# A change to a kernel

A Trainium2 kernel in raw Bass. Each change is traced through the code before it is run; then its result is given, and at the end why.

## The inputs

From the reference program:

~~~python
D_MODEL = 1024
BATCH = 1
SEQ = 256
DEPTH = 1
HEAD_DIM = 64
N_NSA_HEADS = 8
N_NSA_KV = 2
NSA_REP = N_NSA_HEADS // N_NSA_KV
N_FOX_HEADS = 4
N_SB_HEADS = 4
D_NSA = N_NSA_HEADS * HEAD_DIM
D_FOX = N_FOX_HEADS * HEAD_DIM
D_SB = N_SB_HEADS * HEAD_DIM
D_MIX = D_NSA + D_FOX + D_SB
N_NSA_BRANCH = 3
CMP_LEN = 32
CMP_STRIDE = 16
CMP_HIDDEN = 128
SEL_LEN = 64
SEL_TOPK = 16
WINDOW = 512
Q_BLOCK = 128
N_EXPERTS = 32
TOP_K = 4
D_EXPERT = D_MODEL
SWIGLU_LIMIT = 7.0
SWIGLU_ALPHA = 1.702
MOE_BLOCK = 256
DEEPNORM_ALPHA = (2 * DEPTH) ** 0.25
DEEPNORM_BETA = (8 * DEPTH) ** -0.25
LN_EPS = 1e-5
RMS_EPS = 1e-6
NEG_INF = -1e30
FORGET_BIAS_INIT = 3.0
COL_NSA_Q = D_NSA
COL_NSA_KV = N_NSA_BRANCH * 2 * N_NSA_KV * HEAD_DIM
COL_NSA_GATE = N_NSA_BRANCH * N_NSA_HEADS
COL_FOX_QKV = 3 * D_FOX
COL_FOX_F = N_FOX_HEADS
COL_SB_QKV = 3 * D_SB
OFF_NSA_KV = COL_NSA_Q
OFF_NSA_GATE = OFF_NSA_KV + COL_NSA_KV
OFF_FOX_QKV = OFF_NSA_GATE + COL_NSA_GATE
F32 = jnp.float32
~~~

The reference program's inputs, by name, type and shape:

~~~text
x: float32 [1, 256, 1024]
w_in: float32 [1, 1024, 2844]
b_in: float32 [1, 2844]
cmp_pos_k: float32 [1, 32, 64]
cmp_pos_v: float32 [1, 32, 64]
cmp_w1_k: float32 [1, 2048, 128]
cmp_w2_k: float32 [1, 128, 64]
cmp_w1_v: float32 [1, 2048, 128]
cmp_w2_v: float32 [1, 128, 64]
g_out: float32 [1, 1024]
w_out: float32 [1, 1024, 1024]
ln1_g: float32 [1, 1024]
ln1_b: float32 [1, 1024]
router_w: float32 [1, 1024, 32]
router_b: float32 [1, 32]
w_gate_up: float32 [1, 32, 1024, 2048]
b_gate_up: float32 [1, 32, 2048]
w_down: float32 [1, 32, 1024, 1024]
b_down: float32 [1, 32, 1024]
ln2_g: float32 [1, 1024]
ln2_b: float32 [1, 1024]
~~~

## The kernel

This version passes the check below. Parts that the changes do not touch are left out, as marked.

~~~python
from contextlib import ExitStack
import concourse.bass as bass
from concourse import mybir
ALU = mybir.AluOpType
ACT = mybir.ActivationFunctionType
AX = mybir.AxisListType
F32 = mybir.dt.float32
BF16 = mybir.dt.bfloat16
U32 = mybir.dt.uint32
I32 = mybir.dt.int32
P = 128
TOKENS = 256
TB = TOKENS // P
D = 1024
KT = D // P
DH = 64
CMP_LEN, CMP_STRIDE, CMP_BLOCKS = 32, 16, 16
N_EXPERTS = 32
TOP_K = 4
PAIRS = N_EXPERTS // 2
IN_ORDER = 3
# ... lines 22 to 24 left out
EXPERTS_PADDED = N_EXPERTS + 2
GU_CHUNKS = 4
DN_CHUNKS = 4
assert KT == 2 * GU_CHUNKS == 2 * DN_CHUNKS
ALPHA = 2.0 ** 0.25
# ... lines 30 to 33 left out
NOT_ROUTED = -4096.0
# ... lines 35 to 42 left out
def hybrid_layer(nc, x, w_in, b_in, pos_k, pos_v, w1_k, w2_k, w1_v, w2_v, g_out, w_out, ln1_g, ln1_b,
                 router_w, router_b, w_gu, b_gu, w_dn, b_dn, ln2_g, ln2_b, out):
    with ExitStack() as ctx:
        def sb(name, cols, dt=F32):
            return ctx.enter_context(nc.sbuf_tensor(name, [P, cols], dt))
# ... lines 48 to 69 left out
            def take(cols, **shape):
                a = region[:, at[0]:at[0] + cols]
                at[0] += cols
                if shape:
                    names = " ".join(shape)
                    a = a.rearrange(f"p ({names}) -> p {names}", **shape)
                return a
            return take
        X = sb("X", TB * D)
        x_sb = X[:, :].rearrange("p (b d) -> p b d", b=TB)
# ... lines 80 to 83 left out
        take = carver(S2[:, :])
        x1T = take(KT * TOKENS, k=KT, t=TOKENS)
# ... lines 86 to 89 left out
        rw = take(KT * N_EXPERTS, k=KT, e=N_EXPERTS)
        take = carver(S2[:, KT * TOKENS:])
# ... lines 92 to 94 left out
        take = carver(S2[:, :])
# ... lines 96 to 99 left out
        actT = take(512, c=4, s=P)
        ysb = take(1024, n=2, d=512)
# ... lines 102 to 109 left out
        CT = take(TB * P, b=TB, t=P)
        oh = take(TB * P, b=TB, s=P)
        sel = take(2 * SLOTS, e=2, s=SLOTS)
# ... lines 113 to 123 stand in the diff
        pidx = take(SLOTS)
        posm = take(EXPERTS_PADDED * TB, e=EXPERTS_PADDED, b=TB)
        wts = take(EXPERTS_PADDED * TB, e=EXPERTS_PADDED, b=TB)
        lg = take(TB * N_EXPERTS, b=TB, e=N_EXPERTS)
        msk = take(TB * N_EXPERTS, b=TB, e=N_EXPERTS)
# ... lines 129 to 131 left out
        rb = take(N_EXPERTS)
# ... lines 133 to 136 left out
        curx = take(2)
        xw = take(2)
        ecnt = take(2)
# ... lines 140 to 145 stand in the diff
        take = carver(reg_b)
        QUARTER = GU // GU_CHUNKS
        qn = take(4 * TOKENS, r=4, t=TOKENS)
# ... lines 149 to 153 left out
        take = carver(reg_b[:, QUARTER:])
# ... lines 155 to 164 left out
        take = carver(reg_b[:, QUARTER:QUARTER + 4096])
# ... lines 166 to 168 left out
        take = carver(reg_b[:, QUARTER + 4096:QUARTER + 4096 + 4 * 288])
# ... lines 170 to 172 left out
        take = carver(reg_b[:, kv2_at:QUARTER])
# ... lines 174 to 177 left out
        take = carver(S2[:, 5888:])
# ... lines 179 to 187 left out
        take = carver(reg_a[:, 0:GU // 2])
# ... lines 189 to 192 left out
        sp = [take(768) for _ in range(2)]
# ... lines 194 to 199 left out
        lgT = S2[:, 6400:6656].rearrange("p (b t) -> p b t", b=TB)
        take = take_b
# ... lines 202 to 217 left out
        PB = [ctx.enter_context(nc.psum_tensor(f"PB{i}", [P, 512], F32)) for i in range(8)]
# ... lines 219 to 227 left out
        s_gul = [[sem(f"s_gul{e}{c}") for c in range(GU_CHUNKS)] for e in range(2)]
        s_dnl = [[sem(f"s_dnl{e}{c}") for c in range(DN_CHUNKS)] for e in range(2)]
# ... lines 230 to 254 left out
        NU = len(units)
        NSA = 8
        op_order = [(0, b, h) for b in range(TB) for h in range(2)] + \
# ... lines 258 to 263 stand in the diff
        def need(eng, what):
            n, v = ready[what]
            eng.wait_ge(s[n], v)
        def chain(eng, name):
            n = [0]
            def link(ins):
                n[0] += 1
                ins.then_inc(s[name], 1)
                eng.wait_ge(s[name], n[0])
            return link
        @block.sync
        def _(sp_):
            sp = sp_
            sp.dma_start(x_sb, x[0].rearrange("(b p) d -> p b d", p=P)).then_inc(s["x_in"], 16)
# ... lines 278 to 288 left out
            def load_gu(i, par, c):
                kk = KT // GU_CHUNKS
                src = gu_v[2 * i + par] if isinstance(i, int) else gu_v[bass.ds(2 * i + par, 1)].rearrange("e p h m n -> (e p) h m n")
                sp.dma_start(gu_slot[par][:, kk * c:kk * c + kk, :], src[:, c // 2, 2 * (c % 2):2 * (c % 2) + 2, :]).then_inc(s_gul[par][c], 16)
# ... lines 293 to 296 left out
            def count_extra_blocks(e):
                n = sp.value_load(nx[0:1, e:e + 1] if isinstance(e, int) else nx[0:1, bass.ds(e, 1)], min_val=0, max_val=MAX_EXTRA)
                sp.reg_add(xcount, xcount, n)
# ... lines 300 to 313 left out
            for t, src in ((lng, ln1_g), (lnb, ln1_b)):
                sp.dma_start(t, src[0:1, :].broadcast_to([P, D])).then_inc(s["ln_ld"], 16)
# ... lines 316 to 332 left out
            sp.wait_ge(s["nx_ok"], 1)
            def next_gu(i, par):
                for c in range(GU_CHUNKS):
                    xc = use_by_extra_blocks(c)
                    sp.wait_ge(s["guc"], i * (2 * GU_CHUNKS) + (par * GU_CHUNKS + c + 1))
                    sp.wait_ge(s["xguc"], xc)
                    load_gu(i + 1, par, c)
            def next_dn(i, par):
                for c in range(DN_CHUNKS):
                    xc = use_by_extra_blocks(c)
                    sp.wait_ge(s["dn_used"], i * (2 * DN_CHUNKS) + (par * DN_CHUNKS + c + 1))
                    sp.wait_ge(s["xdnc"], xc)
                    load_dn(i + par, 1 - par, c)
            with sp.Fori(0, PAIRS - 1 - IN_ORDER) as i:
                for par in range(2):
# ... lines 348 to 358 stand in the diff
            sp.wait_ge(s["xguc"], use_by_extra_blocks(GU_CHUNKS - 1))
            for t, src in ((fg, ln2_g), (fb, ln2_b)):
                sp.dma_start(t, src[0:1, :].broadcast_to([P, D])).then_inc(s["ln2_ld"], 16)
# ... lines 362 to 367 left out
        @block.gpsimd
        def _(pool):
            link = chain(pool, "p_self")
# ... lines 371 to 376 stand in the diff
                        pattern=[[-1, P]], channel_multiplier=1))
            sel_op(out=causal[:, P:384], in_=causal[:, P:384], compare_op=ALU.is_ge, fill=MASKED, base=P,
                   pattern=[[-1, 256]], channel_multiplier=1).then_inc(s["tables"], 1)
            pool.iota(dist[:, 0:P], [[1, P]], base=0, channel_multiplier=-1,
                      allow_small_or_imprecise_dtypes=True).then_inc(s["tables"], 1)
            pool.iota(dist[:, P:384], [[1, 256]], base=-P, channel_multiplier=-1,
# ... lines 383 to 386 left out
            sel_op(out=le_ones[:, 0:P], in_=le_ones[:, 0:P], compare_op=ALU.is_ge, fill=0.0, base=0,
                   pattern=[[1, P]], channel_multiplier=-1).then_inc(s["tables"], 1)
            link(pool.memset(neg_ge, -1.0))
            sel_op(out=neg_ge, in_=neg_ge, compare_op=ALU.is_ge, fill=0.0, base=0,
                   pattern=[[-1, P]], channel_multiplier=1).then_inc(s["tables"], 1)
# ... lines 392 to 394 left out
            pool.tensor_scalar(pidx[32:64, :], pidx[32:64, :], -32.0, None, ALU.add).then_inc(s["tables"], 1)
            pool.wait_ge(s["tables"], 7)
            link(pool.memset(avail, 1.0))
            sel_op(out=avail[:, 0:1], in_=avail[:, 0:1], compare_op=ALU.is_ge, fill=0.0, base=-(CMP_LEN - 1),
                   pattern=[[0, 1]], channel_multiplier=1).then_inc(s["tables"], 1)
# ... lines 400 to 402 left out
            sel_op(out=before[:, 0:P], in_=before[:, 0:P], compare_op=ALU.is_ge, fill=0.0, base=-1,
                   pattern=[[1, P]], channel_multiplier=-1).then_inc(s["tables"], 1)
# ... lines 405 to 407 left out
            link(sel_op(out=vmask, in_=vmask, compare_op=ALU.is_ge, fill=0.0, base=0, pattern=[[-16, 8]],
                        channel_multiplier=1))
            sel_op(out=vmask, in_=vmask, compare_op=ALU.is_ge, fill=0.0, base=15, pattern=[[16, 8]],
                   channel_multiplier=-1).then_inc(s["masks"], 1)
            pool.memset(kcz, 0.0).then_inc(s["masks"], 1)
            link(pool.memset(cm, 0.0))
            sel_op(out=cm, in_=cm, compare_op=ALU.is_ge, fill=MASKED, base=-(CMP_LEN - 1),
                   pattern=[[P, TB], [-CMP_STRIDE, 16]], channel_multiplier=1).then_inc(s["masks"], 1)
            pool.wait_ge(s["proj"], NL)
            for t, base, fill in ((strict_add, 0.0, MASKED), (strict_01, 1.0, 0.0)):
                link(pool.memset(t, base))
                link(sel_op(out=first_keys(t), in_=first_keys(t), compare_op=ALU.is_ge, fill=fill, base=-1,
                            pattern=[[0, 2], [1, 256]], channel_multiplier=-1))
                sel_op(out=last_keys(t), in_=last_keys(t), compare_op=ALU.is_ge, fill=fill, base=-1,
                       pattern=[[0, 2], [1, P]], channel_multiplier=-1).then_inc(s["masks"], 1)
            for j in range(2):
# ... lines 424 to 426 left out
                pool.tensor_tensor(zm[j], zc[j], strict_add, ALU.add).then_inc(s["zmk"], 1)
# ... lines 428 to 440 left out
        def _(act):
# ... lines 442 to 482 left out
            act.activation(gs, gs, ACT.Exp, scale=-1.0).then_inc(s["g_exp"], 1)
# ... lines 484 to 486 left out
            act.activation(PcT, PB[4][:, 0:256], ACT.Copy).then_inc(s["csc"], 1)
# ... lines 488 to 496 left out
            def pta(u):
# ... lines 498 to 500 left out
                act.activation(PT[u % 2][:, 0:384], PB[4][:, 0:384], ACT.Copy).then_inc(s["pta"], 1)
            def squares(i):
                kind, r = o_order[i]
                last = {"nsa": 2 * r + 2, "fox": 9 + r, "sb": NU + 1 + r}[kind]
                act.wait_ge(s["pv"], last)
                ps = PB[6 + i % 2][:, 0:256]
                g = {"nsa": 0, "fox": 1, "sb": 2}[kind]
                first = r == 0
# ... lines 509 to 511 left out
                act.activation(oT[:, i, :], ps, ACT.Copy, scale=cols[:, G_OUT_COL + i:G_OUT_COL + i + 1]).then_inc(s["oscaled"], 1)
            for t in range(NSA + 3):
                if t < NSA:
                    exps(t)
                if t == 1:
                    act.wait_ge(s["pct"], 1)
                    act.activation(PcT, PB[5][:, 0:256], ACT.Copy).then_inc(s["pct_sb"], 1)
# ... lines 519 to 531 left out
            act.activation(y[:, 1, :], x_sb[:, 1, :], ACT.Copy, scale=ALPHA).then_inc(s["xa"], 1)
# ... lines 533 to 552 left out
            act.dma_start(bgu[32:32 + N_EXPERTS, 0:D], b_gu[0][:, D:2 * D]).then_inc(s["bgu_ld"], 16)
            for b in range(TB):
                for h in range(2):
                    act.wait_ge(s["x1t"], 2 * b + h + 1)
                    act.activation(x1T[:, 4 * h:4 * h + 4, P * b:P * b + P],
# ... lines 558 to 564 stand in the diff
                act.dma_start(ysb[32 * r:32 * r + 32, h, :], b_dn[0][:, 512 * h:512 * h + 512]).then_inc(s["bdn_ld"], 16)
            for b in range(TB):
                act.wait_ge(s["ract"], b + 1)
                act.activation(lg[:, b, :], lg[:, b, :], ACT.Exp).then_inc(s["rsum"], 1)
            def slots_to_sbuf(h, bank, n):
                act.wait_ge(s["ga"], n)
                act.activation(xg[:, 4 * h:4 * h + 4, :].rearrange("p k s -> p (k s)"), PB[bank][:, :], ACT.Copy)\
# ... lines 572 to 576 left out
            def extra_slots():
# ... lines 578 to 580 left out
                act.activation(xrows, PB[4][:, 0:256], ACT.Copy).then_inc(s["xgs"], 1)
                act.wait_ge(s["xgt"], xc)
                act.activation(yx[:, 0:KT * XSLOTS], PB[4][:, 256:512], ACT.Copy).then_inc(s["xxg"], 1)
# ... lines 584 to 594 left out
            def extra_outputs():
                act.wait_ge(s["xdnc"], act.snap(act.snap(xcount, min_val=0, max_val=96) * 4 + DN_CHUNKS, min_val=1, max_val=4 * 97))
                act.activation(yx, PB[6][:, :], ACT.Copy).then_inc(s["xyd"], 1)
# ... lines 598 to 600 left out
            def act_columns(bank, n):
                act.wait_ge(s["at"], n)
                act.activation(actT[:, :, :].rearrange("p c s -> p (c s)"), PB[bank][:, :], ACT.Copy)\
                   .then_inc(s["actT"], 1)
            def combine_weights(n):
                act.wait_ge(s["ct"], n)
                act.wait_ge(s["comb"], n)
                act.activation(CT[:, :, :].rearrange("p b t -> p (b t)"), PB[6][:, 0:256], ACT.Copy)\
                   .then_inc(s["ct_sb"], 1)
            def expert_output(e, n):
                act.wait_ge(s["dn_used"], n * DN_CHUNKS)
                act.activation(ysb[64 * e:64 * e + 64, 1, :], PB[7][64:128, :], ACT.Copy).then_inc(s["ysb_ok"], 1)
            def extra_blocks(t):
                n = act.value_load(nx[0:1, t:t + 1] if isinstance(t, int) else nx[0:1, bass.ds(t, 1)], min_val=0,
                                   max_val=MAX_EXTRA)
                with act.If(n > 0):
                    with act.Fori(0, n):
                        extra_slots()
                        extra_sigmoid()
                        extra_act_copy()
# ... lines 621 to 634 stand in the diff
                act_columns(5, 2 * i + 2)
                slots_to_sbuf(1, 4, 2 * i + 4)
                expert_output(1, 2 * i + 2)
                sigmoid(2 * i + 3)
# ... lines 639 to 658 stand in the diff
            def every_fourth(a, m):
                return a.rearrange("p (q m) -> p m q", m=4)[:, m, :]
            def mm(o, l, r, start, stop):
                return mm_(o, l, r, start=start, stop=stop, skip_group_check=True)
            pe.wait_ge(s["cst"], 1)
            for n in (4, 4, 1):
                mm(PB[7][:, 0:P * n], ident, ident.unsqueeze(1).broadcast_to([P, n, P]), True, True)
            pe.wait_ge(s["x_in"], 16)
            for b4 in range(4):
                for k in (2 * b4, 2 * b4 + 1):
                    for b in range(TB):
                        ins = tr(PB[b4][:, (k % 2) * 256 + P * b:(k % 2) * 256 + P * b + P],
                                 x_sb[:, b, P * k:P * k + P], ident)
                ins.then_inc(s["xt_ps"], 1)
            pe.wait_ge(s["rows_ld"], 16 * 8)
            tr(PB[7][:, 0:N_ROWS], rows[0:N_ROWS, :], ident[0:N_ROWS, 0:N_ROWS]).then_inc(s["rows_ps"], 1)
            pe.wait_ge(s["xt_sb"], 4)
# ... lines 676 to 681 stand in the diff
                grp = fdict[base][2] if base in fdict else toks[base][3]
                pe.wait_ge(s_win[grp], 16)
                if n >= NL:
# ... lines 685 to 688 left out
                for k in range(KT):
                    if base in fdict:
                        c = fdict[base][1]
# ... lines 692 to 747 left out
            def transposes(u):
                pe.wait_ge(s["scaled"], u + 1)
                l = L[u % 3]
                for h in range(2):
# ... lines 752 to 759 left out
                    tr(PB[4 + h][:, 256:384], l[:, 384 + 256 * h:512 + 256 * h], ident).then_inc(s["pts"], 1)
            def values(u):
# ... lines 762 to 768 left out
                for h in range(2):
# ... lines 770 to 772 left out
                    first = kind == "fox" or (kind == "sel" and r % 2 == 0)
# ... lines 774 to 846 left out
            def out_project(n):
# ... lines 848 to 850 left out
                if n >= 6:
                    pe.wait_ge(s["ymix"], n - 4)
# ... lines 853 to 882 left out
            pe.wait_ge(s["ymix"], 1)
# ... lines 884 to 892 left out
            out_project(5)
            group_squares(2)
            for n in range(6, 12):
# ... lines 896 to 908 stand in the diff
                        if k < 2:
                            ins.then_inc(s[("xguc", "xdnc")[k]], 1)
                    ins.then_inc(s["x1t"], 1)
                if b == 0:
                    pe.wait_ge(s["ymix"], 11)
                stay_busy(PB[3], 1)
                for k in range(KT):
# ... lines 916 to 935 stand in the diff
                        ins = mm(PB[bank][:, P * k:P * k + P], x_sb[:, b, P * (4 * h + k):P * (4 * h + k) + P],
                                 oh[:, b, :], k == 0 and b == 0, b == TB - 1)
                if k == 3:
                    ins.then_inc(s["ga"], 1)
            def combine(parts=range(4)):
                for n in parts:
                    b, h = n // 2, n % 2
                    ins = mm(acc(b, h)[:, :], CT[:, b, :], ysb[:, h, :], False, False)
                if n == 3:
                    ins.then_inc(s["comb"], 1)
            def gate_up_chunk(c, e):
                for k in range(2 * c, 2 * c + 2):
                    for n in range(4):
                        ins = mm(PB[4 + n // 2][64 * (n % 2):64 * (n % 2) + 64, :], xg[:, k, 64 * e:64 * e + 64],
                                 gu_slot[e][:, k, 512 * n:512 * n + 512], k == 0, False)
                return ins
# ... lines 952 to 957 left out
            def gate_up_bias(e):
                for n in range(4):
                    r = 32 * (n // 2)
                    ins = mm(PB[4 + n // 2][64 * (n % 2):64 * (n % 2) + 64, :], sel[r:r + 32, e, :],
                             bgu[r:r + 32, 512 * (n % 2):512 * (n % 2) + 512], False, True)
                return ins
# ... lines 964 to 968 left out
            def gate_up(e, loaded, n):
                for c in range(GU_CHUNKS):
                    pe.wait_ge(s_gul[e][c], 16 * loaded)
                    gate_up_chunk(c, e).then_inc(s["guc"], 1)
                pe.wait_ge(s["oht"], n)
                gate_up_bias(e).then_inc(s["gu"], 1)
            def down_chunk(c):
                for k in range(2 * c, 2 * c + 2):
                    for h in range(2):
                        ins = mm(PB[7][64 * h:64 * h + 64, :], actT[:, k % 4, 64 * (k // 4):64 * (k // 4) + 64],
                                 dn_slot[:, k, 512 * h:512 * h + 512], k == 0, k == KT - 1)
                return ins
            def extra_down_chunk(c):
                for k in range(2 * c, 2 * c + 2):
                    for h in range(2):
                        r = 64 * h + 32 * (k % 2)
# ... lines 985 to 998 stand in the diff
                    ins = tr(PB[5][:, P * c:P * c + P], every_fourth(act_sb, c), ident)
                ins.then_inc(s["at"], 1)
            def weight_transposes():
                for b in range(TB):
                    ins = tr(PB[6][:, P * b:P * b + P], ohw[:, b, :], ident)
                ins.then_inc(s["ct"], 1)
            pe.wait_ge(s["ohs"], 1)
            gather(0, 6)
            gather(1, 7)
# ... lines 1008 to 1020 stand in the diff
            def extra_gather():
                pe.reg_add(xcount, xcount, 1)
                xc = pe.snap(xcount, min_val=1, max_val=96)
                pe.wait_ge(s["xoh"], xc)
                for b in range(TB):
                    for q in range(4):
                        ins = mm(PB[4][32 * q:32 * q + 32, 0:256], ohx[:, b, :], x_sb[:, b, 256 * q:256 * q + 256],
# ... lines 1028 to 1043 left out
            def extra_combine():
                xc = pe.snap(xcount, min_val=1, max_val=96)
                pe.wait_ge(s["xyd"], xc)
                for b in range(TB):
                    for h in range(2):
                        mm(acc(b, h)[:, :], CTx[64 * h:64 * h + 64, b, :], yx[64 * h:64 * h + 64, :], False, False)
            def extra_blocks(e, loaded, t, activated, slots_copied, outputs_copied):
                count = pe.value_load(nx[0:1, t:t + 1] if isinstance(t, int) else nx[0:1, bass.ds(t, 1)], min_val=0,
                                      max_val=MAX_EXTRA)
                with pe.If(count > 0):
                    with pe.Fori(0, count):
                        pe.wait_ge(s["act"], activated)
                        pe.wait_ge(s["xg_ok"], slots_copied)
                        extra_gather()
                        for c in range(GU_CHUNKS):
# ... lines 1059 to 1066 stand in the diff
                        pe.wait_ge(s["xactT"], xc)
                        for c in range(DN_CHUNKS):
                            pe.wait_ge(s_dnl[e][c], 16 * loaded)
# ... lines 1070 to 1087 stand in the diff
                gather(0, 6)
                extra_blocks(1, i + 1, 2 * i + 1, 2 * i + 2, 2 * i + 3, 2 * i + 1)
                act_transposes(2 * i + 2)
                gather(1, 4)
                down(1, i + 1, 2 * i + 2)
# ... lines 1093 to 1139 stand in the diff
            link = chain(dve, "v_self")
            ts, tt, stt, cp = dve.tensor_scalar, dve.tensor_tensor, dve.scalar_tensor_tensor, dve.tensor_copy
            dve.wait_ge(s["tables"], 3)
            dve.wait_ge(s["cst"], 1)
            link(tt(fold2, ident[:, 0:64], ident[:, 64:128], ALU.add))
            tt(fold, fold2[:, 0:32], fold2[:, 32:64], ALU.add).then_inc(s["foldok"], 1)
            for r in range(4):
                for g in range(2):
                    stt(alibi[:, 2 * r + g, :], dist, slope(4 * g + r), causal, ALU.mult, ALU.add)
            for b in (0, 2):
                dve.wait_ge(s["xt_ps"], b + 1)
                cp(xT[:, 2 * b:2 * b + 2, :].rearrange("p k t -> p (k t)"), PB[b][:, :]).then_inc(s["xt_sb"], 1)
            dve.wait_ge(s["rows_ps"], 1)
            cp(cols, PB[7][:, 0:N_ROWS]).then_inc(s["kvp_ok"], 1)
# ... lines 1154 to 1156 left out
            def evict(n):
# ... lines 1158 to 1162 left out
                base = name.split(".")[0]
# ... lines 1164 to 1186 left out
            ts(gs, V[:, :, V_GATE:V_GATE + 24], -80.0, None, ALU.max).then_inc(s["g_in"], 1)
            dve.wait_ge(s["hid"], 1)
            cp(hx, PB[4][:, 0:P]).then_inc(s["hid"], 1)
# ... lines 1190 to 1202 left out
            tt(hu, h2, ha, ALU.mult).then_inc(s["hid_dve"], 1)
# ... lines 1204 to 1214 left out
            tt(VCZ, PB[7][:, 0:DH].unsqueeze(1).broadcast_to([P, 8, DH]),
               vmask.unsqueeze(2).broadcast_to([P, 8, DH]), ALU.mult).then_inc(s["kcv_sb"], 1)
# ... lines 1217 to 1221 left out
            tt(Lc3, Lc3, cmx.unsqueeze(2).broadcast_to([P, 16, 16]), ALU.subtract).then_inc(s["cexp_in"], 1)
            evict(11)
            def compressed_probabilities():
# ... lines 1225 to 1232 left out
                tt(Lc3, Lc3, csm.unsqueeze(2).broadcast_to([P, 16, 16]), ALU.mult).then_inc(s["pc"], 1)
            def ttr(u):
# ... lines 1235 to 1247 left out
                ts(nmx[u % 3], m, -1.0, None, ALU.mult).then_inc(s["ttr"], 1)
            def scale(u):
# ... lines 1250 to 1266 left out
            def add_square(i):
                kind, r = o_order[i]
                if r > 0:
                    dve.wait_ge(s["oscaled"], i + 1)
                    a = ssq[:, {"nsa": 0, "fox": 1, "sb": 2}[kind], :]
                    tt(a, a, sq, ALU.add).then_inc(s["ssq_acc"], 1)
                    dve.wait_ge(s["ssq_acc"], sum(1 for _, q in o_order[:i + 1] if q > 0))
            for t in range(NSA + 3):
# ... lines 1275 to 1286 left out
                if t == 7:
                    dve.wait_ge(s["lf_act"], 1)
                    stt(lf, V[:, :, V_F:V_F + 4], 0.0, lt, ALU.min, ALU.subtract).then_inc(s["logf"], 1)
                    dve.wait_ge(s["logf"], 1)
                    for b in range(TB):
                        cp(lfb[:, b, :, :], lf[:, b, :].unsqueeze(2).broadcast_to([P, 4, P])).then_inc(s["logf"], 1)
                if t == NSA + 1:
                    dve.wait_ge(s["clq"], 1)
                    cp(ncq.rearrange("p b h -> p (b h)"), PB[3][:, 0:8]).then_inc(s["clq_sb"], 1)
# ... lines 1296 to 1304 left out
            def copy_sb_scores(j):
                dve.wait_ge(s["zs"], j + 1)
                cp(zc[j][:, 0:384], PB[0][:, 0:384])
                cp(zc[j][:, 384:768], PB[1][:, 0:384]).then_inc(s["zcp"], 1)
            def softplus(j):
# ... lines 1310 to 1312 left out
                tt(sp[j], sp[j], strict_01, ALU.mult).then_inc(s["spm"], 1)
# ... lines 1314 to 1333 left out
            def mean_square(g):
                dve.wait_ge(s["ssqm"], 2 * g + 2)
                ts(rms[:, 2 * g:2 * g + 2], PB[0][:, 2 * g:2 * g + 2], 1.0 / (512, 256, 256)[g], RMS_EPS, ALU.mult,
                   ALU.add).then_inc(s["rms_in"], 1)
            def add_mixed(n):
# ... lines 1339 to 1341 left out
                if n > 0:
                    dve.wait_ge(s["ymix"], n)
                yh = y[:, b, 512 * h:512 * h + 512]
                stt(yh, PB[op_bank[n]][:, :], rms[:, 2 * g + b:2 * g + b + 1], yh, ALU.mult, ALU.add)\
                    .then_inc(s["ymix"], 1)
            mean_square(0)
            dve.wait_ge(s["xa"], 1)
# ... lines 1349 to 1364 left out
            def norm(v, b, n, g, bt, dst, loaded, place=lambda a: a, view=lambda a: a):
                o = 24 + 4 * b
                link(dve.bn_aggr(st[:, o:o + 2], st[:, 12 * b:12 * b + 12]))
                ts(st[:, o + 1:o + 2], st[:, o + 1:o + 2], LN_EPS, None, ALU.add).then_inc(s["lnstat"], 1)
                dve.wait_ge(s[loaded], 48 if loaded == "ln_ld" else 32)
# ... lines 1370 to 1374 left out
                for h in range(2):
                    c = slice(512 * h, 512 * h + 512)
                    yield stt(place(dst[:, b, c]), view(v[:, b, c]), st[:, o + 2:o + 3], view(bt[:, c]), ALU.mult, ALU.add)
            for b in range(TB):
                for n in ((6,), (8, 9, 10))[b]:
                    add_mixed(n)
                dve.wait_ge(s["ymix"], (7, 11)[b])
                link(half_stats(y, b, 0))
                add_mixed((7, 11)[b])
                dve.wait_ge(s["ymix"], (8, 12)[b])
                link(half_stats(y, b, 1))
                for ins in norm(y, b, b + 1, lng, lnb, x_sb, "ln_ld", by_rows, in_order):
# ... lines 1387 to 1393 stand in the diff
                link(tt(oh4[:, b, :, :], iota_s[:, 0:N_EXPERTS].unsqueeze(2).broadcast_to([P, N_EXPERTS, 4]),
                        idx4f[:, 4 * b:4 * b + 4].unsqueeze(1).broadcast_to([P, N_EXPERTS, 4]), ALU.is_equal))
                dve.tensor_reduce(msk[:, b, :], oh4[:, b, :, :], AX.X, ALU.add).then_inc(s["route"], 1)
                ts(lg[:, b, :], lg[:, b, :], m8[:, b, 0:1], None, ALU.subtract).then_inc(s["ract"], 1)
            dve.wait_ge(s["x1ok"], 2 * TB)
# ... lines 1399 to 1417 stand in the diff
                dst = nx[:, 0:N_EXPERTS] if j == MAX_EXTRA - 1 else n_sum[j % 2]
                ins = stt(dst, count, float(SLOTS + XSLOTS * j), n_sum[(j - 1) % 2], ALU.is_gt, ALU.add)
                if j < MAX_EXTRA - 1:
                    link(ins)
            ins.then_inc(s["nx_ok"], 1)
            for b in range(TB):
                dve.wait_ge(s["rsum"], b + 1)
                link(dve.tensor_tensor_reduce(lg[:, b, :], lg[:, b, :], msk[:, b, :], 1.0, 0.0, ALU.mult, ALU.add,
# ... lines 1426 to 1433 left out
            def one_hots(step):
# ... lines 1435 to 1440 left out
                ins.then_inc(s["ohs"], 1)
            def expert_rows(e):
                ts(sel[:, e, :], pidx, ecnt[:, e:e + 1], None, ALU.is_equal).then_inc(s["oht"], 1)
            def next_expert_rows(e, n):
                ts(ecnt[:, e:e + 1], ecnt[:, e:e + 1], 2.0, None, ALU.add).then_inc(s["cse"], 1)
# ... lines 1446 to 1454 left out
            def activations(gate, up, rows, a, g_ok, clip, sig, done, count):
                g, u, a = gt[0:rows, :], ut[0:rows, :], a[0:rows, :]
                ts(g, gate, LIMIT, None, ALU.min).then_inc(s[g_ok], 1)
                ts(u, up, LIMIT, -LIMIT, ALU.min, ALU.max).then_inc(s[clip], 1)
                dve.wait_ge(s[clip], count)
                dve.wait_ge(s[sig], count)
                stt(a, u, 1.0, a, ALU.add, ALU.mult).then_inc(s[done], 1)
# ... lines 1462 to 1465 left out
            def extra_one_hots():
# ... lines 1467 to 1471 left out
                ts(curx, curx, -float(XSLOTS), None, ALU.add).then_inc(s["xcur"], 1)
# ... lines 1473 to 1485 left out
            def expert_activations(n):
                dve.wait_ge(s["gu"], n)
                activations(PB[4][:, :], PB[5][:, :], P, act_sb, "g_ok", "clip", "sig", "act", n)
            def expert_output(e, n):
                dve.wait_ge(s["dn_used"], n * DN_CHUNKS)
                cp(ysb[64 * e:64 * e + 64, 0, :], PB[7][0:64, :]).then_inc(s["ysb_dv"], 1)
# ... lines 1492 to 1494 left out
            def first_extra_slots(t):
                at = (lambda a: a[:, t:t + 1, :]) if isinstance(t, int) else (lambda a: a[:, bass.ds(t, 1), :])
                n = extra_count(t)
                with dve.If(n > 0):
                    ts(curx, at(posm).rearrange("p e b -> p (e b)"), -float(SLOTS - XSLOTS), None, ALU.add)
                    cp(xw, at(wts).rearrange("p e b -> p (e b)")).then_inc(s["xin"], 1)
# ... lines 1501 to 1503 left out
            def extra_blocks(t, activations_done):
                n = extra_count(t)
                with dve.If(n > 0):
                    extra_activations(activations_done)
                dve.nop()
                with dve.If(n > 1):
                    with dve.Fori(1, n):
                        extra_one_hots()
                        extra_activations(activations_done)
                dve.nop()
            def next_one_hots(i):
                cp(curp, posm[:, 2:4, :].rearrange("p e b -> p (e b)") if isinstance(i, int) else
                   posm[:, bass.ds(2 * i + 2, 2), :].rearrange("p e b -> p (e b)"))
                cp(curw, wts[:, 2:4, :].rearrange("p e b -> p (e b)") if isinstance(i, int) else
                   wts[:, bass.ds(2 * i + 2, 2), :].rearrange("p e b -> p (e b)")).then_inc(s["cur"], 1)
                dve.wait_ge(s["cur"], i + 1)
                dve.wait_ge(s["ct"], i + 1)
                dve.wait_ge(s["ga"], 2 * i + 2)
                one_hots(1)
            first_extra_slots(0)
# ... lines 1524 to 1531 stand in the diff
                extra_blocks(2 * i + 1, 2 * i + 2)
                expert_output(1, 2 * i + 2)
                first_extra_slots(2 * i + 2)
                expert_activations(2 * i + 3)
# ... lines 1536 to 1553 stand in the diff
                    dve.wait_ge(s["comb"], PAIRS + 1 + 2 * b + h)
                    ins = dve.bn_stats(st[:, 12 * b + 6 * h:12 * b + 6 * h + 6], PB[2 * b + h][:, :])
                link(ins)
                link(dve.bn_aggr(st[:, o:o + 2], st[:, 12 * b:12 * b + 12]))
                ts(st[:, o + 1:o + 2], st[:, o + 1:o + 2], LN_EPS, None, ALU.add).then_inc(s["lnstat"], 1)
            dve.wait_ge(s["ln2_ld"], 32)
            for b in range(TB):
# ... lines 1561 to 1566 left out
                for h in range(2):
                    c = slice(512 * h, 512 * h + 512)
                    stt(yf[:, b, c], yf[:, b, c], st[:, o + 2:o + 3], fb[:, c], ALU.mult, ALU.add).then_inc(s["fout"], 1)
# ... lines 1570 to 1590 left out
~~~

## The check

Each version is built for the chip and then run in the instruction-level simulator with its race detector on. The run must end, and the outputs must be finite and agree with the reference within bounds. A version can fail by a data race, a semaphore race, a deadlock, NaN or inf, wrong values, a read of memory that it has not written, or a refusal by the build. The simulator fills memory that was never written with NaN and refuses most reads of bytes that still belong to an earlier tile. The race detector takes semaphore waits and drains, with what follows from them, as order. Queue order serves between TensorE's matmuls and transposes, except in the row-tile case below; on another engine it does not order a compute instruction's write after an earlier compute instruction's read, whatever the distance. It also counts as data races, when nothing orders them, two engines on one PSUM bank and 32-partition quadrant, reads included; two matmuls from different row tiles of one tiling mode into one bank and quadrant; and two Pool instructions in which different Q7 cores both read or both write the same 16 partitions, the cores being counted from each operand's start partition. A wait on an engine's compute instruction covers its earlier compute instructions. Most reads of SBUF or PSUM bytes last written under another tensor's name are refused, padding included.

## Change 1, to the kernel above

~~~diff
--- before.py
+++ after.py
@@ -113,11 +113,9 @@
         yf = S2[:, 0:TB * D].rearrange("p (b d) -> p b d", b=TB)
         take = carver(reg_a)
         fg, fb = take(D), take(D)
-        x_plain = take(TB * D, b=TB, d=D)
-        y_last = take(512)
-        CT_last = take(TB * P, b=TB, t=P)
-        ohw_last = take(TB * P, b=TB, s=P)
-        K = sb("K", 1202)
+        y_30, y_31 = take(512), take(512)
+        CT_swap = take(TB * P, b=TB, t=P)
+        K = sb("K", 1330)
         take = carver(K[:, :])
         ident = take(P)
         iota_s = take(SLOTS)
@@ -140,6 +138,7 @@
         row1 = take(16)
         before = take(2 * P)
         fold = take(N_EXPERTS)
+        ident_alpha = take(P)
         idx8 = sb("idx8", TB * 8, U32)
         nx = sb("nx", EXPERTS_PADDED, I32)
         idx4f = sb("idx4f", TB * 4)
@@ -258,6 +257,7 @@
                    [(g, b, h) for b in range(TB) for g in (1, 2) for h in range(2)]
         op_bank = [7] + [1 + n % 5 for n in range(len(op_order) - 1)]
         x1t_bank = lambda b, h: (6, 4)[b] + h
+        router_bank = (6, 4)
         op_k = ((0, 1, 2, 3), (4, 5), (6, 7))
         o_order = [("nsa", r) for r in range(4)] + [("fox", 0), ("fox", 1), ("sb", 0), ("sb", 1)]
         o_index = {k: i for i, k in enumerate(o_order)}
@@ -348,11 +348,18 @@
                     count_extra_blocks(2 * i + par)
                     next_gu(i, par)
                     next_dn(i, par)
-            with sp.Fori(PAIRS - 1 - IN_ORDER, PAIRS - 1) as i:
+            with sp.Fori(PAIRS - 1 - IN_ORDER, PAIRS - 2) as i:
                 for par in range(2):
                     count_extra_blocks(2 * i + par)
                     next_dn(i, par)
                     next_gu(i, par)
+            last = PAIRS - 2
+            count_extra_blocks(2 * last)
+            next_dn(last, 0)
+            next_gu(last, 0)
+            count_extra_blocks(2 * last + 1)
+            next_gu(last, 1)
+            next_dn(last, 1)
             count_extra_blocks(N_EXPERTS - 2)
             next_dn(PAIRS - 1, 0)
             sp.wait_ge(s["guc"], (N_EXPERTS - 1) * GU_CHUNKS)
@@ -371,6 +378,9 @@
             sel_op = pool.affine_select
             link(pool.memset(ident, 0.0))
             sel_op(out=ident, in_=ident, compare_op=ALU.not_equal, fill=1.0, base=0, pattern=[[-1, P]],
+                   channel_multiplier=1).then_inc(s["cst"], 1)
+            link(pool.memset(ident_alpha, 0.0))
+            sel_op(out=ident_alpha, in_=ident_alpha, compare_op=ALU.not_equal, fill=ALPHA, base=0, pattern=[[-1, P]],
                    channel_multiplier=1).then_inc(s["cst"], 1)
             link(pool.memset(causal, 0.0))
             link(sel_op(out=causal[:, 0:P], in_=causal[:, 0:P], compare_op=ALU.is_ge, fill=MASKED, base=0,
@@ -558,7 +568,7 @@
                                    PB[x1t_bank(b, h)][:, :].rearrange("p (k t) -> p k t", k=4), ACT.Copy)\
                        .then_inc(s["x1tsb"], 1)
                 act.wait_ge(s["lgp"], b + 1)
-                act.activation(lgT[:, b, :], PB[b][:, 0:P], ACT.Copy).then_inc(s["lgc"], 1)
+                act.activation(lgT[:, b, :], PB[router_bank[b]][:, 0:P], ACT.Copy).then_inc(s["lgc"], 1)
             act.wait_ge(s["x1ok"], 2 * TB)
             for r in range(4):
                 h = r % 2
@@ -621,14 +631,14 @@
                         extra_outputs()
                 act.nop()
             act.wait_ge(s["wt_ps"], 1)
-            act.activation(CT[:, 0, :], PB[1][:, 0:P], ACT.Copy).then_inc(s["ysb_ok"], 1)
+            act.activation(CT[:, 0, :], PB[7][:, 0:P], ACT.Copy).then_inc(s["ysb_ok"], 1)
             sigmoid(1)
             act.wait_ge(s["nx_ok"], 1)
             extra_blocks(0)
             act_columns(5, 1)
             combine_weights(1)
-            expert_output(0, 1)
             with act.Fori(0, PAIRS - 1) as i:
+                expert_output(0, 2 * i + 1)
                 sigmoid(2 * i + 2)
                 slots_to_sbuf(0, 6, 2 * i + 3)
                 extra_blocks(2 * i + 1)
@@ -639,20 +649,17 @@
                 extra_blocks(2 * i + 2)
                 act_columns(5, 2 * i + 3)
                 combine_weights(i + 2)
-                expert_output(0, 2 * i + 3)
-            for b in range(TB):
-                for h in range(2):
-                    c = slice(512 * h, 512 * h + 512)
-                    act.activation(x_plain[:, b, c].rearrange("p (q m) -> p q m", q=P),
-                                   x_sb[:, b, c].rearrange("p (m q) -> p q m", q=P), ACT.Copy, scale=ALPHA)\
-                       .then_inc(s["xa"], 1)
-            act.wait_ge(s["ct"], PAIRS + 1)
-            act.activation(CT_last[:, :, :].rearrange("p b t -> p (b t)"), PB[6][:, 0:256], ACT.Copy).then_inc(s["ct_sb"], 1)
+            act.wait_ge(s["ct_sb"], PAIRS)
+            for e in range(2):
+                act.activation(CT_swap[64 - 64 * e:128 - 64 * e, :, :], CT[64 * e:64 * e + 64, :, :], ACT.Copy)\
+                   .then_inc(s["ct_sb"], 1)
             sigmoid(N_EXPERTS)
+            act.wait_ge(s["dn_used"], (N_EXPERTS - 1) * DN_CHUNKS)
+            act.activation(y_30[64:128, :], PB[7][64:128, :], ACT.Copy).then_inc(s["ysb_ok"], 1)
             act_columns(5, N_EXPERTS)
             extra_blocks(N_EXPERTS - 1)
             act.wait_ge(s["dn_used"], N_EXPERTS * DN_CHUNKS)
-            act.activation(y_last[64:128, :], PB[7][64:128, :], ACT.Copy).then_inc(s["ysb_ok"], 1)
+            act.activation(y_31[64:128, :], PB[7][64:128, :], ACT.Copy).then_inc(s["ysb_ok"], 1)
         @block.tensor
         def _(pe):
             mm_, tr = pe.matmul, pe.transpose
@@ -676,6 +683,10 @@
             def stay_busy(bank, n):
                 for _ in range(n):
                     mm(bank[:, 0:2 * P], ident, before, True, True)
+            acc = lambda b, h: PB[2 * b + h]
+            def residual(b, h):
+                mm(acc(b, h)[:, :].rearrange("p (q m) -> p q m", m=4), ident_alpha,
+                   x_sb[:, b, 512 * h:512 * h + 512].rearrange("p (m q) -> p q m", m=4), True, False)
             def project(n):
                 name = outputs[n]
                 base = name.split(".")[0]
@@ -896,13 +907,15 @@
                 out_project(n)
             pe.wait_ge(s["ln_ld"], 48)
             pe.wait_ge(s["foldok"], 1)
+            pe.wait_ge(s["cst"], 2)
             for b in range(TB):
                 if b == 1:
-                    stay_busy(PB[3], 5)
+                    pe.wait_ge(s["ymix"], 12)
+                    residual(0, 0)
+                    residual(0, 1)
+                    stay_busy(PB[3], 1)
                 for h in range(2):
                     pe.wait_ge(s["x1ok"], 2 * b + h + 1)
-                    if b == 1 and h == 0:
-                        pe.wait_ge(s["ymix"], 12)
                     for k in range(4):
                         ins = tr(PB[x1t_bank(b, h)][:, P * k:P * k + P],
                                  x_sb[:, b, P * (4 * h + k):P * (4 * h + k) + P], ident)
@@ -916,20 +929,19 @@
                     if k % 4 == 0:
                         pe.wait_ge(s["x1tsb"], 2 * b + k // 4 + 1)
                     q = 32 * (k % 4)
-                    ins = mm(PB[b][q:q + 32, 0:P], rw[:, k, :], x1T[:, k, P * b:P * b + P], k < 4, k >= 4)
+                    ins = mm(PB[router_bank[b]][q:q + 32, 0:P], rw[:, k, :], x1T[:, k, P * b:P * b + P], k < 4, k >= 4)
                 ins.then_inc(s["lgp"], 1)
                 pe.wait_ge(s["lgc"], b + 1)
-                mm(PB[b][:, 256:256 + N_EXPERTS], lgT[:, b, :], fold, True, True).then_inc(s["lgt"], 1)
+                mm(PB[router_bank[b]][:, 256:256 + N_EXPERTS], lgT[:, b, :], fold, True, True).then_inc(s["lgt"], 1)
             pe.wait_ge(s["route"], 1)
-            mm(PB[2][:, 0:32], before[:, 0:P], msk[:, 0, :], True, False)
-            mm(PB[2][:, 32:64], before[:, P:256], msk[:, 0, :], False, False)
-            mm(PB[2][:, 64:96], before[:, P:256], msk[:, 0, :], False, False)
-            stay_busy(PB[3], 2)
+            mm(PB[5][:, 0:32], before[:, 0:P], msk[:, 0, :], True, False)
+            mm(PB[5][:, 32:64], before[:, P:256], msk[:, 0, :], False, False)
+            mm(PB[5][:, 64:96], before[:, P:256], msk[:, 0, :], False, False)
+            residual(1, 0)
             pe.wait_ge(s["route"], 2)
-            mm(PB[2][:, 32:64], before[:, 0:P], msk[:, 1, :], False, False)
-            mm(PB[2][:, 64:96], before[:, P:256], msk[:, 1, :], False, True).then_inc(s["cntp"], 1)
-            stay_busy(PB[3], 2)
-            acc = lambda b, h: PB[2 * b + h]
+            mm(PB[5][:, 32:64], before[:, 0:P], msk[:, 1, :], False, False)
+            mm(PB[5][:, 64:96], before[:, P:256], msk[:, 1, :], False, True).then_inc(s["cntp"], 1)
+            residual(1, 1)
             def gather(h, bank, parts=range(4)):
                 for k in parts:
                     for b in range(TB):
@@ -985,14 +997,18 @@
                         ins = mm(PB[6][r:r + 32, :], actTx[:, k % 4, 32 * (k // 4):32 * (k // 4) + 32],
                                  dn_slot[:, k, 512 * h:512 * h + 512], k < 2, k >= KT - 2)
                 return ins
-            def down(e, loaded, n, first=False):
+            def outputs_of_30(b):
+                for h in range(2):
+                    mm(acc(b, h)[:, :], (CT, CT_swap)[h][64 * h:64 * h + 64, b, :], y_30[64 * h:64 * h + 64, :], False, False)
+            def down(e, loaded, n):
                 pe.wait_ge(s["actT"], n)
-                if not first:
-                    pe.wait_ge(s["ysb_ok"], n)
-                    pe.wait_ge(s["ysb_dv"], n - 1)
+                pe.wait_ge(s["ysb_ok"], n)
+                pe.wait_ge(s["ysb_dv"], n)
                 for c in range(DN_CHUNKS):
                     pe.wait_ge(s_dnl[e][c], 16 * loaded)
                     down_chunk(c).then_inc(s["dn_used"], 1)
+                    if isinstance(n, int) and n == N_EXPERTS and c < TB:
+                        outputs_of_30(c)
             def act_transposes(n):
                 pe.wait_ge(s["act"], n)
                 for c in range(4):
@@ -1008,13 +1024,12 @@
             def expert_weight_transposes():
                 pe.wait_ge(s["wts_ok"], 1)
                 for r in range(4):
-                    ins = mm(PB[1][32 * r:32 * r + 32, 0:P], lg[:, r // 2, :], ident, True, True)
+                    ins = mm(PB[7][32 * r:32 * r + 32, 0:P], lg[:, r // 2, :], ident, True, True)
                 ins.then_inc(s["wt_ps"], 1)
             def expert_biases():
-                pe.wait_ge(s["nx_ok"], 1)
                 for r in range(4):
                     b, h = r // 2, r % 2
-                    ins = mm(acc(b, h)[:, :], CT[32 * r:32 * r + 32, 0, :], ysb[32 * r:32 * r + 32, h, :], True, False)
+                    ins = mm(acc(b, h)[:, :], CT[32 * r:32 * r + 32, 0, :], ysb[32 * r:32 * r + 32, h, :], False, False)
                 ins.then_inc(s["comb"], 1)
             xcount = pe.alloc_register("pe_extra_blocks")
             pe.reg_mov(xcount, 0)
@@ -1059,8 +1074,7 @@
                             extra_gate_up_chunk(c, e).then_inc(s["xguc"], 1)
                         extra_gate_up_bias(e).then_inc(s["xgu"], 1)
                         pe.wait_ge(s["ysb_ok"], outputs_copied + 1)
-                        if not (isinstance(outputs_copied, int) and outputs_copied == 0):
-                            pe.wait_ge(s["ysb_dv"], outputs_copied)
+                        pe.wait_ge(s["ysb_dv"], outputs_copied + 1)
                         extra_act_transposes()
                         xc = pe.snap(xcount, min_val=1, max_val=96)
                         pe.wait_ge(s["xctd"], xc)
@@ -1070,18 +1084,19 @@
                             extra_down_chunk(c).then_inc(s["xdnc"], 1)
                         extra_combine()
                 pe.nop()
-            expert_weight_transposes()
             pe.wait_ge(s["xg_ok"], 2)
             pe.wait_ge(s["bgu_ld"], 32)
+            pe.wait_ge(s["nx_ok"], 1)
             gate_up(0, 1, 1)
+            expert_weight_transposes()
             pe.wait_ge(s["ysb_ok"], 1)
             pe.wait_ge(s["bdn_ld"], 64)
             expert_biases()
             extra_blocks(0, 1, 0, 1, 2, 0)
             act_transposes(1)
             weight_transposes()
-            down(0, 1, 1, first=True)
             with pe.Fori(0, PAIRS - 1) as i:
+                down(0, i + 1, 2 * i + 1)
                 gate_up(1, i + 1, 2 * i + 2)
                 pe.wait_ge(s["ohs"], i + 2)
                 pe.wait_ge(s["ct_sb"], i + 1)
@@ -1093,47 +1108,23 @@
                 pe.wait_ge(s["xg_ok"], 2 * i + 4)
                 gate_up(0, i + 2, 2 * i + 3)
                 pe.wait_ge(s["ysb_ok"], 2 * i + 3)
-                pe.wait_ge(s["ysb_dv"], 2 * i + 2)
+                pe.wait_ge(s["ysb_dv"], 2 * i + 3)
                 combine(range(3))
                 extra_blocks(0, i + 2, 2 * i + 2, 2 * i + 3, 2 * i + 4, 2 * i + 2)
                 act_transposes(2 * i + 3)
                 weight_transposes()
                 combine(range(3, 4))
-                down(0, i + 2, 2 * i + 3)
-            def outputs_of_30(b):
-                for h in range(2):
-                    mm(acc(b, h)[:, :], CT[0:64, b, :], ysb[0:64, h, :], False, False)
-            def last_weight_transposes():
-                pe.wait_ge(s["ohs"], PAIRS + 2)
-                pe.wait_ge(s["ct_sb"], PAIRS)
-                for b in range(TB):
-                    ins = tr(PB[6][:, P * b:P * b + P], ohw_last[:, b, :], ident)
-                ins.then_inc(s["ct"], 1)
-            for c in range(GU_CHUNKS):
-                pe.wait_ge(s_gul[1][c], 16 * PAIRS)
-                gate_up_chunk(c, 1).then_inc(s["guc"], 1)
-                if c == 0:
-                    pe.wait_ge(s["ysb_ok"], N_EXPERTS)
-                    pe.wait_ge(s["ysb_dv"], N_EXPERTS - 1)
-                if c < 2:
-                    outputs_of_30(c)
-                if c == 2:
-                    last_weight_transposes()
-            pe.wait_ge(s["oht"], N_EXPERTS)
-            gate_up_bias(1).then_inc(s["gu"], 1)
-            pe.wait_ge(s["xa"], 1 + 2 * TB)
+            gate_up(1, PAIRS, N_EXPERTS)
+            down(0, PAIRS, N_EXPERTS - 1)
+            act_transposes(N_EXPERTS)
+            extra_blocks(1, PAIRS, N_EXPERTS - 1, N_EXPERTS, 2 * PAIRS, N_EXPERTS - 1)
+            pe.wait_ge(s["ct_sb"], PAIRS + 2)
+            down(1, PAIRS, N_EXPERTS)
+            pe.wait_ge(s["ysb_ok"], N_EXPERTS + 1)
+            pe.wait_ge(s["ysb_dv"], N_EXPERTS + 1)
             for b in range(TB):
                 for h in range(2):
-                    mm(acc(b, h)[:, :], ident, x_plain[:, b, 512 * h:512 * h + 512], False, False)
-            pe.wait_ge(s["ct_sb"], PAIRS + 1)
-            act_transposes(N_EXPERTS)
-            extra_blocks(1, PAIRS, N_EXPERTS - 1, N_EXPERTS, 2 * PAIRS, N_EXPERTS - 1)
-            down(1, PAIRS, N_EXPERTS)
-            pe.wait_ge(s["ysb_ok"], N_EXPERTS + 1)
-            pe.wait_ge(s["ysb_dv"], N_EXPERTS)
-            for b in range(TB):
-                for h in range(2):
-                    mm(acc(b, h)[:, :], CT_last[64 * h:64 * h + 64, b, :], y_last[64 * h:64 * h + 64, :], False, True)\
+                    mm(acc(b, h)[:, :], (CT_swap, CT)[h][64 * h:64 * h + 64, b, :], y_31[64 * h:64 * h + 64, :], False, True)\
                         .then_inc(s["comb"], 1)
         @block.vector
         def _(dve):
@@ -1387,7 +1378,7 @@
                     ins.then_inc(s["x1ok"], 1)
             def route(b):
                 dve.wait_ge(s["lgt"], b + 1)
-                link(tt(lg[:, b, :], PB[b][:, 256:256 + N_EXPERTS], rb, ALU.add))
+                link(tt(lg[:, b, :], PB[router_bank[b]][:, 256:256 + N_EXPERTS], rb, ALU.add))
                 link(dve.max(m8[:, b, :], lg[:, b, :]))
                 link(dve.max_index(idx8[:, 8 * b:8 * b + 8], m8[:, b, :], lg[:, b, :]))
                 link(cp(idx4f[:, 4 * b:4 * b + 4], idx8[:, 8 * b:8 * b + 4]))
@@ -1399,19 +1390,19 @@
             route(0)
             dve.memset(posm[:, N_EXPERTS:, :], NOT_ROUTED)
             dve.memset(wts[:, N_EXPERTS:, :], 0.0)
-            dve.memset(ecnt[:, 0:1], 0.0)
+            dve.memset(ecnt[:, 0:1], 0.0).then_inc(s["ysb_dv"], 1)
             link(dve.memset(ecnt[:, 1:2], 1.0))
             route(1)
             dve.wait_ge(s["cntp"], 1)
             dve.wait_ge(s["route"], 2)
             pm = posm[:, 0:N_EXPERTS, :].rearrange("p e b -> p b e")
-            link(stt(pm, PB[2][:, 0:2 * N_EXPERTS].rearrange("p (b e) -> p b e", b=TB), -NOT_ROUTED, msk, ALU.add, ALU.mult))
+            link(stt(pm, PB[5][:, 0:2 * N_EXPERTS].rearrange("p (b e) -> p b e", b=TB), -NOT_ROUTED, msk, ALU.add, ALU.mult))
             ts(pm, pm, NOT_ROUTED, None, ALU.add).then_inc(s["routed"], 1)
             dve.wait_ge(s["routed"], 1)
             tt(oh.rearrange("p b (e s) -> p b e s", e=2), iota_s.unsqueeze(1).unsqueeze(1).broadcast_to([P, TB, 2, SLOTS]),
                posm[:, 0:2, :].rearrange("p e b -> p b e").unsqueeze(3).broadcast_to([P, TB, 2, SLOTS]), ALU.is_equal)\
                 .then_inc(s["ohs"], 1)
-            count = PB[2][:, 64:96]
+            count = PB[5][:, 64:96]
             n_sum = [oh4[:, 0, 8 * j:8 * j + 8, :].rearrange("p e k -> p (e k)") for j in range(2)]
             link(ts(n_sum[0], count, float(SLOTS), None, ALU.is_gt))
             for j in range(1, MAX_EXTRA):
@@ -1524,8 +1515,8 @@
             expert_activations(1)
             extra_blocks(0, 1)
             next_one_hots(0)
-            expert_output(0, 1)
             with dve.Fori(0, PAIRS - 1) as i:
+                expert_output(0, 2 * i + 1)
                 first_extra_slots(2 * i + 1)
                 expert_activations(2 * i + 2)
                 next_expert_rows(0, 2 * i + 1)
@@ -1536,18 +1527,14 @@
                 next_expert_rows(1, 2 * i + 2)
                 extra_blocks(2 * i + 2, 2 * i + 3)
                 next_one_hots(i + 1)
-                expert_output(0, 2 * i + 3)
             t = N_EXPERTS - 1
-            for b in range(TB):
-                for j in range(2):
-                    ins = ts(ohw_last[:, b, 64 * j:64 * j + 64], iota_s, posm[:, t, b:b + 1], wts[:, t, b:b + 1], ALU.is_equal,
-                             ALU.mult)
-            ins.then_inc(s["ohs"], 1)
             first_extra_slots(t)
             expert_activations(N_EXPERTS)
+            dve.wait_ge(s["dn_used"], (N_EXPERTS - 1) * DN_CHUNKS)
+            cp(y_30[0:64, :], PB[7][0:64, :]).then_inc(s["ysb_dv"], 1)
             extra_blocks(t, N_EXPERTS)
             dve.wait_ge(s["dn_used"], N_EXPERTS * DN_CHUNKS)
-            cp(y_last[0:64, :], PB[7][0:64, :]).then_inc(s["ysb_dv"], 1)
+            cp(y_31[0:64, :], PB[7][0:64, :]).then_inc(s["ysb_dv"], 1)
             for b in range(TB):
                 o = 24 + 4 * b
                 for h in range(2):
~~~

### Trace

1. The diff in order.
- Carve: `x_plain`, `y_last`, `CT_last`, `ohw_last` go; `y_30`, `y_31`, `CT_swap` come in `reg_a`. K grows 1202 to 1330 for `ident_alpha`.
- `router_bank = (6, 4)`.
- SP: the last looped pair is peeled, and par 1 loads gate/up before down.
- Pool: `ident_alpha`, with `cst` to 2.
- ACT: router copy from `router_bank`, `CT` from PB7, `expert_output(0, ...)` moved to the loop top, tail with `CT_swap`, `y_30`, `y_31`.
- PE: `residual` into PB0..3, counts into PB5, weight transposes into PB7, biases accumulate, `down` waits changed, `down(0)` moved to the loop top, new tail.
- DVE: `ysb_dv` gets an early increment, bank renames, `expert_output(0, ...)` moved, new tail.

2. Is `ident_alpha` complete before use? Its 128 columns equal 1330 - 1202. `link(pool.memset(...))` waits, the select increments `cst` to 2, and PE has `pe.wait_ge(s["cst"], 2)` before `residual`. Other readers need only the first increment. Closed.

3. Does `residual` meet a live bank? `residual(0, 0)` and `(0, 1)` write PB0 and PB1 after `ymix` 12, so DVE has read every out-projection. `residual(1, 0)` and `(1, 1)` write PB2 and PB3, after the same wait; the remaining `stay_busy(PB[3], 1)` precedes them on PE. `x_sb` block 0 was covered by `x1ok` 2 and block 1 by `x1ok` 4. The residual clears the bits over the full bank on all quadrants, then sets them, so `expert_biases` with start False adds. Numerically sound.

4. Router and count banks. Block 0 writes PB6 after `x1tsb` 1, when ACT has copied PB6. Block 1 writes PB4 after `x1tsb` 3; k = 4 waits for 4, which frees PB5 for the counts. DVE reads the counts in PB5 until `nx_ok`, and PE has `pe.wait_ge(s["nx_ok"], 1)` before `gate_up(0, 1, 1)`. PB6's router logits are read before `ohs`, on which `gather(0, 6)` waits. PB7 was gathered into, copied out, and `xg_ok` 2 precedes the weight transposes there. All closed.

5. `ysb_ok` and `ysb_dv` counts. ACT: `CT` copy gives 1, then two per trip, `expert_output(0, 1)` in trip 0 giving 2; DVE: the memset gives 1, the same afterwards. `down(0, 1, 1)` needs 1 and 1. At i = 0, `down(1, 1, 2)` needs 2 and 2, which are expert 0's copies. At i = 7, `down(0, 8, 15)` needs 15 = 1 + 14. After i = 14 both stand at 31; `down(0, 16, 31)` needs 31; `y_30` makes 32, `down(1, 16, 32)` needs 32; `y_31` makes 33. `extra_blocks` with `outputs_copied` 0, 2i+1 and 31 asks for 1, 2i+2 and 32, which match. PB7 is protected.

6. SP tail, a possible cycle? `next_gu(14, 1)` waits for `guc` 112 + 4 + c + 1, expert 29's gate/up. `next_dn(14, 1)` waits for `dn_used` 117 to 120, expert 29's down. PE does both inside trip 14 before the tail needs the loads. No cycle shows. Importantly, neither wait says anything about expert 30's activations.

7. PE order round the loop edge. Inside the loop a trip starts with `down(0, i + 1, 2 * i + 1)` whose first line is `pe.wait_ge(s["actT"], n)`, and only then comes `gate_up(1, ...)`. That wait also tells PE that ACT has finished `act_columns(5, 2 * i + 1)`, the read of PB5. Does the tail keep it?
 At i = 14 the last PE work is `act_transposes(31)`, writing PB5 columns 0..511 and incrementing `at` to 31; then `weight_transposes()` into PB6, and `combine(range(3, 4))`, whose printed bodies hold no wait. The loop ends, and next is `gate_up(1, PAIRS, N_EXPERTS)`, ahead of `down(0, PAIRS, N_EXPERTS - 1)`.

8. Which waits stand in that `gate_up`? `pe.wait_ge(s_gul[e][c], 16 * loaded)` with e = 1, value 256: by step 6 this load depends on expert 29's gate/up and may have landed long ago. `gate_up_chunk(0, 1)` then writes `PB[4 + n // 2]`, n = 2 and 3 being PB5, all four quadrants. `oht` is waited on only after all four chunks.
 On ACT, `act_columns(5, 2 * i + 3)` at i = 14 waits for `at` 31 and reads all of PB5 into `actT`. Its increment, `actT` 31, is first waited on in `down(0, 16, 31)`, after the gate/up. So a TensorE write and a ScalarE read of PB5 have no order. Could another ACT or DVE increment stand in? PE makes no wait on any engine between the transposes and that write except the DMA count. Nothing does. The Trainium skill's PSUM page says such a pair on one bank and quadrant is a collision, and reads may return wrong data. In the removed tail, `down(0, i + 2, 2 * i + 3)` in the loop gave the wait first.

9. The rest of the tail. `CT_swap` follows `ct_sb` 16; that copy waited for `ct` 16 and `comb` 16, after `gate_up(0, 16, 31)`, so its bytes in `reg_a` are no longer read as gate/up weights. PE waits for `ct_sb` 18. `outputs_of_30` uses `CT[0:64]` with `y_30[0:64]` and `CT_swap[64:128]` with `y_30[64:128]`, matching expert 30; the final pair matches expert 31. `comb` runs 1 + 15 + 4, and DVE waits for 17 to 20. These close.

10. Weighing. Counts, banks at the start and the residual agree. The reordered tail drops the one wait between ACT's read of PB5 and the next gate/up write there. The pair is unordered on every schedule, whatever the routing, and only a race detector need see it. The forecast is a data race on PSUM bank 5 after the last loop trip.

Verdict before the run: it fails with a data race (chance of passing: 5 in 100).

### Result

The version failed with a data race.

~~~text
PsumBankConflict: PSUM bank conflict (core 0): Activation READ(PB5) and the earlier PE WRITE(PB5) both use PSUM bank 5, partitions 0-31, and nothing orders them: the earlier instruction is PE instruction #2780 and engine Activation is only synchronized with PE instructions through #2770.
Prior Instruction I-2818 :  PE Matmult out=[dt.float32@PB5_set:[[512, 64], [1, 512]]] in=[dt.float32@WB_set+3072:[[40960, 128], [1, 512]], dt.float32@S2_set+192:[[6656, 128], [1, 64]]] start_tensor_calc=False stop_tensor_calc=False tile_size=(128, 64) tile_position=(0, 0) 
Current Instruction I-1365 : ACT Activation wait:S[s_at]>=R[Activation_tmp_1252] out=[dt.float32@S2_set+2560:[[6656, 128], [1, 512]]] in=[dt.float32@PB5_set:[[512, 128], [1, 512]], 0, 1, 0] func=ActivationFunctionType.Copy  update:S[s_actT]++1
~~~

## Trying a fix

Steps 7 and 8 found this. The message's ACT read of PB5, waiting on `s_at`, is `act_columns(5, 31)`; the PE write I-2818 is in the tail's `gate_up(1, PAIRS, N_EXPERTS)`. PE #2780 lies beyond ACT's #2770. PE must wait for `actT` 31 before that call.

~~~diff
--- before.py
+++ after.py
@@ -1115,4 +1115,5 @@
                 weight_transposes()
                 combine(range(3, 4))
+            pe.wait_ge(s["actT"], N_EXPERTS - 1)
             gate_up(1, PAIRS, N_EXPERTS)
             down(0, PAIRS, N_EXPERTS - 1)
~~~

The 31st `actT` increment belongs to the PB5 copy itself, so the wait orders every tail write to PB5 after that read. PB4 was released by `act` 31. No cycle appears: ACT needs only `at` 31, issued earlier by PE, and work already issued. Counts and space stay as they were. What remains is a second fault in the extra-block tail, whose bodies are partly left out. Chance of passing: 88 in 100.

The patched version passed the check.

The pass confirms that the wait closes the reported PB5 pair and that no second fault shows; the patched version was not run on a chip. The patch cures the fault and keeps every part of the change. It also holds back the two PB4 matmuls that open the tail's `gate_up`, which need no order against ACT's copy of PB5. Calling `down(0, PAIRS, N_EXPERTS - 1)` before that `gate_up` would also supply the wait.

## Why change 1 failed

The deciding rule, in the task's check and the Trainium skill's PSUM page, is that two engines on one bank and quadrant need ordering; the page says an overlap raises an error and can return wrong data. Before the change, `down(0, i + 2, 2 * i + 3)` ended each trip and protected the tail. On a chip the result could therefore be wrong; this version was not run on one.

The trace in hindsight. The deciding steps, 7 and 8, hold. Recounted, 16 * 16 is 256, the last `at` and `actT` inside the loop are 31, and `comb` reaches 1 + 15 + 4 = 20. The patched version adds only the wait, which supports the closures of steps 2 to 6 and 9 in the simulator. Step 9's claim that the `CT_swap` bytes are "no longer read as gate/up weights" rests on the left-out definition of `gu_slot`.

To carry over. When a call is moved from the end of a loop body to its start and the tail issues its parts in another order, list the waits inside that call and check that the first write to each bank or buffer after the loop is still ordered after its last reader on another engine, by that wait or by another that implies it.
